# A change to a kernel

A Trainium2 kernel in raw Bass. Each change is traced through the code before it is run; then its result is given, and at the end why.

## The inputs

From the reference program:

~~~python
D_MODEL = 1024
BATCH = 1
SEQ = 512
DEPTH = 1
D_MIX = D_MODEL
ATTN_WIDTH = D_MIX // 2
SSM_WIDTH = D_MIX - ATTN_WIDTH
QK_NOPE_DIM = 128
QK_ROPE_DIM = 64
V_HEAD_DIM = 128
N_ATTN_HEADS = ATTN_WIDTH // V_HEAD_DIM
Q_RANK = D_MODEL // 4
KV_RANK = D_MODEL // 8
ROPE_THETA = 10000.0
Q_BLOCK = 128
SSM_GROUP_CH = 16
SSM_GROUPS = SSM_WIDTH // SSM_GROUP_CH
SSM_STATE = 64
DT_MIN = 1e-3
DT_MAX = 1e-1
EPS = 1e-6
SPLITS = (Q_RANK, KV_RANK, QK_ROPE_DIM, ATTN_WIDTH, SSM_WIDTH, SSM_WIDTH)
D_IN = sum(SPLITS)
DEPTH_2 = 2
HEAD_DIM = 64
N_NSA_HEADS = 8
N_NSA_KV = 2
NSA_GROUP = N_NSA_HEADS // N_NSA_KV
N_FOX_HEADS = 8
MIX_WIDTH = (N_NSA_HEADS + N_FOX_HEADS) * HEAD_DIM
N_BRANCH = 3
CMP_LEN = 32
CMP_STRIDE = 16
CMP_HIDDEN = 256
SEL_BLOCK = 64
SEL_TOPK = 16
WINDOW = 512
SEL_Q_BLOCK = 32
ROPE_THETA_2 = 500000.0
ROPE_DIMS = HEAD_DIM // 4
D_FF = 4 * D_MODEL
NORM_EPS = 1e-6
NEG_INF = -1e30
FORCED_SCORE = 1e4
NSA_Q_COLS = N_NSA_HEADS * HEAD_DIM
def setup_inputs(seed=0):
    out = dict(first_inputs(seed))
    for name, value in second_inputs(seed + 1).items():
        if name != "x":
            out[name + "_2"] = value
    return out
def setup_inputs(seed=0):
    import zlib
    import numpy as np
    out = dict(_drawn_inputs(seed))
    spreads = {}
    factors = {'s5_lam_re': 200.0,
     'b_glu': 8.0,
     'b_nsa_gate_2': 36.326,
     'cmp_pos_k_2': 8.0,
     'cmp_b1_k_2': 64.0,
     'cmp_b2_k_2': 200.0,
     'cmp_b1_v_2': 8.0,
     'cmp_b2_v_2': 6.528,
     's5_lam_im': 24.896,
     's5_log_dt': 26.168,
     's5_b_re': 34.376,
     's5_b_im': 34.432,
     's5_c_re': 34.008,
     's5_c_im': 34.472}
    for name, (base, spread) in spreads.items():
        noise = np.random.default_rng([zlib.crc32(name.encode()), seed]).standard_normal(out[name].shape)
        drawn = base * np.exp(spread * noise) if base else spread * noise
        out[name] = __import__('jax').numpy.asarray(drawn.astype(out[name].dtype))
    for name, factor in factors.items():
        out[name] = (out[name] * factor).astype(out[name].dtype)
    return out
~~~

## The kernel

This version passes the check below. Parts that the changes do not touch are left out, as marked.

~~~python
from contextlib import ExitStack
from collections import namedtuple
import numpy as np
import concourse.bass as bass
from concourse import mybir
F32 = mybir.dt.float32
F32R = mybir.dt.float32r
I32 = mybir.dt.int32
ALU = mybir.AluOpType
ACT = mybir.ActivationFunctionType
AX_X = mybir.AxisListType.X
P = 128
SEQ = 512
D = 1024
T = SEQ // P
KD = D // P
# ... lines 17 to 19 left out
WIDE = 512
G, CH, ST = 32, 16, 64
L = 8
NC = SEQ // L
NQ, GQ = 4, 8
SCALE1 = float(NOPE + ROPE1) ** -0.5
DEPTH = 2
HD = 64
# ... lines 28 to 62 left out
def constants():
# ... lines 64 to 71 left out
    c2, s2 = rope_table_2()
# ... lines 73 to 106 left out
DG = 2 * G
DQ = 2 * GQ
NK = L + 1
def one_units(a, unit, colblock, quad, t_blocks, sem):
# ... lines 111 to 113 left out
    quad("gs", [((0, 512), t_blocks(w, (c_gs, c_gs + 512)))], sem.gs_ps, T)
    quad("za", [((0, 448), t_blocks(w, (c_q, 448)))], sem.za_ps, T)
    quad("ga", [((0, 512), t_blocks(w, (c_ga, c_ga + 512)))], sem.ga_ps, T)
# ... lines 117 to 126 left out
def build(nc, a, out, first=True, second=True):
# ... lines 128 to 140 left out
    with ExitStack() as ctx:
        sem = namedtuple("Semaphores", names)(*[ctx.enter_context(nc.semaphore("s_" + n)) for n in names])
# ... lines 143 to 146 left out
        psum = ctx.enter_context(nc.psum_tensor("ps", [P, 8, 512], F32))
        ps = [psum[:, b, :] for b in range(8)]
# ... lines 149 to 153 left out
        ident, swap2 = sb("ident", P), sb("swap2", P)
# ... lines 155 to 172 left out
        BIG = sb("BIG", BIGW)
# ... lines 174 to 328 left out
        def split_lo(eng, l, j):
            u, hi, lo, whole = parts_of(l, j)
            eng.wait_ge(sem.w_hi, NSPLIT * l + j + 1)
            if j == 4 or l and j == 0:
                eng.wait_ge(sem.w_lo, NSPLIT * l + j)
# ... lines 334 to 385 left out
        def norm_evacuate(dve, v, t, low):
            g0 = R_NORM + 8 * (v - 1)
            for half in range(2):
# ... lines 389 to 391 left out
                nc.vector.tensor_tensor(
                    low[0][:, 4 * half:4 * half + 4, P * t:P * t + P],
                    ps[norm_bank(v, t, half)][:].rearrange("p (k n) -> p k n", k=4),
                    gain[:, :, None].to_broadcast([P, 4, P]), ALU.mult).then_inc(sem.x_gained, 1)
# ... lines 396 to 427 left out
        def post_factor(pool, w, t):
# ... lines 429 to 432 left out
            pool_link(nc.gpsimd.tensor_scalar(pms[:, t:t + 1], pms[:, t:t + 1], 1.0 / D, EPS, ALU.mult, ALU.add))
# ... lines 434 to 442 left out
        def post_add(dve, w, t):
            dve.wait_ge(sem.post_rstd, T * w + t + 1)
            dve.wait_ge(sem.post_y, 8 * w + order_of(w).index((t, 1)) + 1)
            nc.vector.scalar_tensor_tensor(X[:, t, :], Y[:, t, :], prstd[:, t:t + 1], X[:, t, :],
                                           ALU.mult, ALU.add).then_inc(sem.x_new, 1)
# ... lines 448 to 513 left out
        def dve_link(ins, eng=nc.vector):
            chains["dve"] += 1
            ins.then_inc(sem.dve_chain, 1)
            eng.wait_ge(sem.dve_chain, chains["dve"])
        def pool_link(ins, eng=nc.gpsimd):
            chains["pool"] += 1
            ins.then_inc(sem.pool_chain, 1)
            eng.wait_ge(sem.pool_chain, chains["pool"])
        def act_link(ins, eng=nc.scalar):
            chains["act"] += 1
            ins.then_inc(sem.act_chain, 1)
            eng.wait_ge(sem.act_chain, chains["act"])
        if first:
            GA, GS = carve(0, T, WIDE), carve(2048, T, WIDE)
            ZT = carve(4096, 4, SEQ)
            YP = carve(6144, T, WIDE)
            ZN = postg[:].rearrange("p (a n) -> p a n", a=2)
            UT = carve(9216, G, NC)
            W1 = carve(11264, DQ, P)
            M3 = carve(13312, DQ, NK * CH)
            U8 = BIG[0:NC, 11264:11264 + G * P].rearrange("p (g n) -> p g n", g=G)
            M1 = carve(15616, DQ, L * CH)
            KT = BIG[0:CH, 11264:11264 + GQ * 240].rearrange("p (g n) -> p g n", g=GQ)
            TMP = BIG[:, 17664:17664 + 1152]
            TT = carve(18816, GQ, P)
            CC, SS_ = carve(19840, DQ, NC), carve(20864, DQ, NC)
            SA, SV = carve(21888, DQ, NC), carve(22912, DQ, NC)
            B1_, B2_ = carve(23936, DQ, CH), carve(24192, DQ, CH)
            BB, BW = carve(24448, DQ, CH), carve(24704, DQ, CH)
            C1_, C2_ = carve(24960, 2, P), carve(25216, 2, P)
            CN = carve(25472, 4, P)
            AR, AI = carve(25984, NK, DG), carve(26560, NK, DG)
            WP = BIG[:, 27136:27136 + 2 * 6 * DG].rearrange("p (a n g) -> p a n g", a=2, n=6)
            YS = BIG[:, 8192:8192 + 512]
            TMP_P = BIG[:, 8704:8704 + 512]
# ... lines 549 to 554 left out
            DK = BIG[0:CH, 28400:28528].rearrange("p (g n) -> p g n", g=GQ)
# ... lines 556 to 571 left out
            swap1, turn = sb("swap1", P), sb("turn", P)
            ass, ams, ars = sb("ass", 2, T), sb("ams", T), sb("ars", 2, T)
        def one_params_dma(act):
# ... lines 575 to 578 left out
            act.dma_start(LDT, a["s5_log_dt"].rearrange("a d g -> a (d g)").to_broadcast([P, DG])).then_inc(sem.par_in, 16)
            for dst, n in ((col, "c_col"), (swap1, "c_swap1"), (turn, "c_turn")):
                act.dma_start(dst[:], a[n]).then_inc(sem.par_in, 16)
            act.dma_start(DROW, a["s5_d"][0].rearrange("(g h) -> g h", h=CH)).then_inc(sem.par_in, 16)
        def one_bc_dma(act, q):
            if q:
                act.wait_ge(sem.b_bar, q)
                act.wait_ge(sem.cT_ps, q)
            gs_ = slice(GQ * q, GQ * q + GQ)
            for d in range(2):
                re, im = (a[n][0, d, gs_].rearrange("g p h -> p g h") for n in ("s5_b_re", "s5_b_im"))
                for dst, parts in ((B1_, (re, im)), (B2_, (im, re))):
                    for o in range(2):
                        act.dma_start(dst[ST * o:ST * o + ST, GQ * d:GQ * d + GQ, :], parts[o]).then_inc(sem.bc_in, 16)
# ... lines 593 to 597 left out
        def one_pe(pe):
# ... lines 599 to 602 left out
            for i in range(2):
                nc.tensor.transpose(ps[6][:, DG * i:DG * i + DG], LAM[:, i, :], ident[0:DG, 0:DG])
            nc.tensor.transpose(ps[6][0:CH, P:P + G], DROW, ident[0:G, 0:G]).then_inc(sem.par_ps, 1)
            def natural(name, bank, m, width, done, k_from=0, k_to=KD):
                wv = block_of(name, pe, 512)
                for k in range(k_from, k_to):
                    last = nc.tensor.matmul(ps[bank][:, 0:width], HT[:, k, P * m:P * m + P], wv[:, k, 0:width],
# ... lines 610 to 630 stand in the diff
            turn_rows(pe)
            pe.wait_ge(sem.u_sb, T)
            for b in range(4):
                for g in range(8):
                    last = nc.tensor.transpose(ps[b][:, NC * g:NC * g + NC], U8[:, 8 * b + g, :], ident[0:NC, 0:NC])
                last.then_inc(sem.uT_ps, 1)
# ... lines 637 to 700 stand in the diff
            mix_pe(pe)
        def s5_pe_c(pe, q):
            pe.wait_ge(sem.bc_in, N_BC * (q + 1))
            if q:
                pe.wait_ge(sem.y_sb, q)
# ... lines 706 to 741 stand in the diff
                pe.wait_ge(sem.cT, q + 1)
                pe.wait_ge(sem.b_bar, q + 1)
                if q:
                    pe.wait_ge(sem.yp, 2 * q)
                    pe.wait_ge(sem.y_sb, q)
            else:
                pe.wait_ge(sem.tap_sb, 2 * q + 1)
            for j in range(4):
                g = 4 * b + j
                lo = ps[4][0:CH, P * j:P * j + P]
                nc.tensor.matmul(lo, BB[:, GQ + g, :], M3[:, GQ + g, CH:NK * CH], start=True, stop=True)
                nc.tensor.matmul(lo[:, P - CH:P], BB[:, g, :], M3[:, g, 0:CH], start=False, stop=True,
                                 skip_group_check=True)
                last = nc.tensor.matmul(ps[5][0:CH, 112 * j:112 * j + 112], BB[:, g, :], M3[:, g, CH:L * CH],
                                        start=True, stop=True)
            last.then_inc(sem.tap_ps, 1)
        def s5_pe_outputs(pe, q):
            pe.wait_ge(sem.toep, 128 * (q + 1))
            pe.wait_ge(sem.state, 3 * q + 3)
            for g in range(GQ):
                y = ps[5][:, NC * g:NC * g + NC]
                nc.tensor.matmul(y, TT[:, g, :], UT[:, GQ * q + g, :], start=True, stop=True)
                nc.tensor.matmul(y[:, 1:NC], M3[:, g, CH:NK * CH], SV[:, g, 0:NC - 1], start=False, stop=True,
                                 skip_group_check=True)
                last = nc.tensor.matmul(y[:, 0:NC - 1], M3[:, GQ + g, 0:L * CH], SV[:, GQ + g, 0:NC - 1][:, ::-1],
                                        start=False, stop=True, skip_group_check=True)
            last.then_inc(sem.y_ps, 1)
        def s5_pe_turn(pe, q):
            pe.wait_ge(sem.y_sb, q + 1)
            for b in range(2):
                for j in range(4):
                    g = 4 * b + j
                    last = nc.tensor.transpose(ps[4 - 2 * b][0:NC, P * j:P * j + P], YS[:, NC * g:NC * g + NC], ident[:])
                last.then_inc(sem.yT_ps, 1)
        def glu_pe(pe):
            pe.wait_ge(sem.ge, 1)
            for m in range(T):
                pe.wait_ge(sem.v1, m + 1)
                for k in range(4):
                    last = nc.tensor.transpose(ps[m][:, P * k:P * k + P], YG[:, m, P * k:P * k + P], ident[:])
# ... lines 782 to 791 left out
        def latent_pe(pe):
            wq = arrived(pe, "uq")
            pe.wait_ge(sem.turned, 4 * NQ)
            for h in range(H1):
                if h == 2:
                    pe.wait_ge(sem.yp, 2 * NQ)
# ... lines 798 to 810 left out
            for r in range(3):
                b = 6 + r % 2
                if r == 0:
                    pe.wait_ge(sem.ga, T)
# ... lines 815 to 825 left out
        def attention_pe(pe):
# ... lines 827 to 832 left out
            for u in range(NU1 + 4):
                if u < NU1:
# ... lines 835 to 837 left out
                    tok = slice(P * m, P * m + P)
# ... lines 839 to 843 left out
                if 0 <= w < NU1:
# ... lines 845 to 849 left out
                    for b in range(T):
                        last = nc.tensor.transpose(ps[3 + w % 2][:, P * b:P * b + P], PR1[:, w % 2, P * b:P * b + P], ident[:])
# ... lines 852 to 862 left out
        def mix_pe(pe):
            for i in range(8):
# ... lines 865 to 873 left out
                for k in range(4):
                    last = nc.tensor.transpose(ps[i][:, P * k:P * k + P], src[:, P * k:P * k + P], ident[:])
                last.then_inc(sem.m1ix_ps, 1)
            pe.wait_ge(sem.m1ix, 8)
            for e, (t, half) in enumerate(MIX_ORDER):
                wv = block_of(f"wo{half}", pe, 512)
                for k in range(KD):
                    last = nc.tensor.matmul(ps[in_bank(t, half)][:], HT[:, k, P * t:P * t + P], wv[:, k, :],
                                            start=(k == 0), stop=(k == KD - 1))
# ... lines 883 to 887 left out
        TT2 = nc.vector.tensor_tensor
        TS = nc.vector.tensor_scalar
        def reduce_angle(x, t1, t2):
            dve_link(TS(t1, x, 1.0 / TWO_PI, ROUND, ALU.mult, ALU.add))
            dve_link(TS(t1, t1, ROUND, None, ALU.subtract))
            for part in (PI2_A, PI2_B, PI2_C):
                dve_link(nc.vector.scalar_tensor_tensor(x, t1, -part, x, ALU.mult, ALU.add))
            dve_link(TS(t1, x, PI_SAFE, -PI_SAFE, ALU.min, ALU.max))
            dve_link(TS(t2, t1, -1.0, None, ALU.mult))
            dve_link(TT2(t2, t2, t1, ALU.max))
            return TS(t2, t2, -1.0, float(np.float32(np.pi / 2)), ALU.mult, ALU.add)
        def cmul(out_c, out_s, ac, as_, bc, bs, t1, t2):
            TT2(t1, as_, bs, ALU.mult)
            TT2(t2, as_, bc, ALU.mult)
# ... lines 902 to 904 left out
            dve_link(TT2(out_s, out_s, t2, ALU.add))
        def one_params(dve):
# ... lines 907 to 917 left out
            dve.wait_ge(sem.amp, NK)
# ... lines 919 to 925 left out
            dve_link(TT2(CRE, CRE, T2, ALU.add))
# ... lines 927 to 929 left out
            dve_link(TT2(DEN, DEN, T1, ALU.add))
# ... lines 931 to 939 left out
            while n < L:
                b = lambda v: v[:, n:n + 1, :].to_broadcast([P, n, DG])
                t1, t2 = TMP[:, 0:n * DG].rearrange("p (n g) -> p n g", g=DG), TMP[:, 512:512 + n * DG].rearrange("p (n g) -> p n g", g=DG)
                cmul(UC[:, n + 1:2 * n + 1, :], US[:, n + 1:2 * n + 1, :], UC[:, 1:n + 1, :], US[:, 1:n + 1, :], b(UC), b(US), t1, t2)
                n *= 2
            TT2(AR, UC, EA, ALU.mult)
            dve_link(TT2(AI, US, EA, ALU.mult))
            nc.vector.tensor_copy(DECAY, EA[:, L, :])
            nc.vector.tensor_copy(WP[:, 0, 0, :], UC[:, L, :])
            dve_link(nc.vector.tensor_copy(WP[:, 1, 0, :], US[:, L, :]))
            for n in range(5):
                c, s = WP[:, 0, n, :], WP[:, 1, n, :]
                cmul(WP[:, 0, n + 1, :], WP[:, 1, n + 1, :], c, s, c, s, TMP[:, 0:DG], TMP[:, DG:2 * DG])
            nc.vector.tensor_copy(T1, T1).then_inc(sem.par, 1)
# ... lines 954 to 966 stand in the diff
                n = 2 ** s
                t = TMP[:, 0:DQ * n].rearrange("p (d g n) -> p d g n", d=2, n=n)
                t2 = four(SA)[:, :, :, 0:n]
# ... lines 970 to 977 stand in the diff
            TT2(four(BB), pg(CRE, CH), four(B1_), ALU.mult)
            TT2(t, pg(CIM, CH), four(B2_), ALU.mult)
            TT2(four(BW), pg(CRE, CH), four(B2_), ALU.mult)
            dve_link(TT2(t2, pg(CIM, CH), four(B1_), ALU.mult))
            TT2(four(BB), four(BB), t, ALU.add)
            dve_link(TT2(four(BW), four(BW), t2, ALU.subtract))
            TS(BW.rearrange("p g n -> p (g n)"), BW.rearrange("p g n -> p (g n)"), col[:, 2:3], None, ALU.mult)\
                .then_inc(sem.b_bar, 1)
# ... lines 986 to 1039 stand in the diff
                dve.wait_ge(sem.st_sb, 2 * q + d + 1)
                TT2(flat(SV, d), flat(CC, d), flat(SA, d), ALU.mult)
                dve.wait_ge(sem.turn_ps, 4 * q + d + 1)
                dve_link(TT2(ps[2 + d][:], ps[2 + d][:], flat(SS_, d), ALU.mult))
                TT2(flat(SV, d), flat(SV, d), ps[2 + d][:], ALU.add).then_inc(sem.turned, 1)
                dve.wait_ge(sem.turned, 4 * q + d + 1)
            def scans(d):
                for g in range(GQ):
                    dg = G * d + GQ * q + g
                    last = nc.vector.tensor_tensor_scan(SA[:, GQ * d + g, :], DECAY[:, dg:dg + 1].to_broadcast([P, NC]),
                                                        SV[:, GQ * d + g, :], 0.0, ALU.mult, ALU.add)
                last.then_inc(sem.state, 1)
            turn_back(0)
# ... lines 1053 to 1062 stand in the diff
                TT2(flat(SV, d), flat(CC, d), flat(SA, d), ALU.mult)
                dve_link(TT2(ps[2 + d][:], ps[2 + d][:], flat(SS_, d), ALU.mult))
                TT2(flat(SV, d), flat(SV, d), ps[2 + d][:], ALU.subtract).then_inc(sem.turned, 1)
                dve.wait_ge(sem.turned, 4 * q + d + 3)
            nc.vector.tensor_copy(DK[:, 0, 0:1], DK[:, 0, 0:1]).then_inc(sem.state, 1)
        def s5_outputs(act, q):
            for b in range(2):
                act.wait_ge(sem.yT_ps, 2 * q + b + 1)
                src = ps[4 - 2 * b][0:NC, :].rearrange("p (g m i n) -> p i m g n", g=4, m=T, i=2)
                for i in range(2):
                    c = CH * (GQ * q + 4 * b)
                    dst = YP[NC * i:NC * i + NC, :, c:c + 4 * CH].rearrange("p m (g n) -> p m g n", g=4)
                    last = nc.scalar.activation(dst, src[:, i, :, :, :], ACT.Copy)
                last.then_inc(sem.yp, 1)
        def one_dve(dve):
            norm_scale(dve, 0, 0)
            norm_scale(dve, 0, 1)
            for t in range(T):
                norm_evacuate_one(nc.vector, dve, t, 0)
# ... lines 1082 to 1094 stand in the diff
            dve_link(nc.vector.tensor_copy(ANG[:, 1, :].rearrange("p (i c) -> p i c", i=L), POS.rearrange("p (c i) -> p i c", i=L)))
            dve_link(TS(ang, ANG[:, 1, :], col[:, 0:1], None, ALU.mult))
            reduce_angle(ang, ROT[:, 0, :], ROT[:, 1, :]).then_inc(sem.angle, 1)
# ... lines 1098 to 1100 left out
            for r in range(3):
# ... lines 1102 to 1106 left out
                TT2(raw, ROT[:, r % 2, :], ps[b][:], ALU.add).then_inc(sem.rope_done, 1)
# ... lines 1108 to 1110 left out
            for m in range(T):
# ... lines 1112 to 1114 left out
                TT2(GTMP[:, m % 2, :], ps[4 + m][:], BGLU, ALU.add).then_inc(sem.glu_x, 1)
# ... lines 1116 to 1146 left out
            for m in range(T):
                dve.wait_ge(sem.mixer_rstd, T + m + 1)
                nc.vector.scalar_tensor_tensor(O1[:, m, :], O1[:, m, :], ars[:, 1, m:m + 1], GA[:, m, :], ALU.mult, ALU.mult)\
# ... lines 1150 to 1153 left out
        def mix1_copy(dve, i, m, row, k0):
            dve.wait_ge(sem.m1ix_ps, i + 1)
            dst = HT[:, k0:k0 + 4, :].rearrange("p k (c i) -> p k i c", i=L)[:, :, 2 * m:2 * m + 2, :]
# ... lines 1157 to 1163 left out
        def one_act(act, post_gain):
# ... lines 1165 to 1172 left out
            for k in range(NK):
# ... lines 1174 to 1183 left out
            def turned_c(q):
                act.wait_ge(sem.cT_ps, q + 1)
                if q:
# ... lines 1187 to 1194 stand in the diff
                        act.wait_ge(sem.toep, 128 * q)
                    nc.scalar.activation(W1[:, 4 * b:4 * b + 4, :], ps[b % 2][:].rearrange("p (g n) -> p g n", g=4), ACT.Copy)\
                        .then_inc(sem.w1T, 1)
            def states_out(q):
                for d in range(2):
                    act.wait_ge(sem.st_ps, 2 * q + d + 1)
                    nc.scalar.activation(SA[:, GQ * d:GQ * d + GQ, :], ps[d][:].rearrange("p (g c) -> p g c", g=GQ), ACT.Copy)\
                        .then_inc(sem.st_sb, 1)
            def taps_out(q, b):
                act.wait_ge(sem.tap_ps, 2 * q + b + 1)
                r = slice(4 * b, 4 * b + 4)
# ... lines 1206 to 1208 left out
            def toeplitz(q):
                act.wait_ge(sem.taps, q + 1)
                if q:
                    act.wait_ge(sem.y_ps, q)
                for i in range(L):
                    c = CH * (L - 1 - i)
                    act.dma_start(TT[CH * i:CH * i + CH, :, :], KT[:, :, c:c + P]).then_inc(sem.toep, 16)
            def outputs(q):
                act.wait_ge(sem.y_ps, q + 1)
                nc.scalar.activation(YS, ps[5][:], ACT.Copy).then_inc(sem.y_sb, 1)
            def gs(m):
                act.wait_ge(sem.gs_ps, m + 1)
# ... lines 1221 to 1230 stand in the diff
                nc.scalar.activation(JUNK_Z[:, 0:128], src[:, 256:384], ACT.Square, accum_out=zss[:, 1:2]).then_inc(sem.za_sq, 1)
                act.wait_ge(sem.za_sq, m + 1)
                if m >= 2:
                    act.wait_ge(sem.znT_ps, m - 1)
                nc.scalar.activation(z[:, 384:448], src[:, 384:448], ACT.Copy)
                nc.scalar.activation(z[:, 448:512], src[:, 384:448], ACT.Copy)
                act.wait_ge(sem.za_rstd, m + 1)
                nc.scalar.activation(z[:, 0:256], src[:, 0:256], ACT.Copy, scale=zrs[:, m, 0:1])
# ... lines 1239 to 1245 stand in the diff
                last.then_inc(sem.znT, 1)
            turned_c(0)
# ... lines 1248 to 1301 stand in the diff
            act.wait_ge(sem.yp, 2 * NQ)
            nc.scalar.activation(YG, YP, ACT.Gelu_apprx_tanh).then_inc(sem.ge, 1)
            for h in range(H1):
# ... lines 1305 to 1334 left out
                act.wait_ge(sem.mixer_sq, T + m)
                nc.scalar.activation(JUNK1, O1[:, m, :], ACT.Square, accum_out=ass[:, 1, m:m + 1]).then_inc(sem.mixer_sq, 1)
            mix_to_norm_act(act, 0, mixed(0), HL_IN, lambda i: split_hi(act, 0, i))
# ... lines 1338 to 1360 stand in the diff
                    pool_link(nc.gpsimd.tensor_scalar(ams[:, m:m + 1], ass[:, o, m:m + 1], 1.0 / WIDE, EPS, ALU.mult, ALU.add))
                    nc.gpsimd.tensor_tensor(ars[:, o, m:m + 1], ams[:, m:m + 1], neghalf[:, 0:1], ALU.pow).then_inc(sem.mixer_rstd, 1)
            mix_to_norm_pool(pool, 0, HL_IN, lambda: [split_lo(pool, 0, j) for j in range(4)])
# ... lines 1364 to 1369 left out
        def q_of(kind, h, t):
            tok = slice(P * t, P * t + P)
# ... lines 1372 to 1386 left out
        def two_pe(pe, l):
# ... lines 1388 to 1392 left out
            def wide_product(bank, j, low, tok=slice(0, SEQ)):
                w = split(pe, l, j)
                for k in range(KD):
                    last = product(bank[:, tok], [v[:, P * k:P * k + P] for v in w],
                                   [v[:, k, tok] for v in (HT_R, low[1])], k == 0, k == KD - 1)
                return last
            def natural(n, t, name, width):
                bank_free(n)
                for k in range(KD):
                    w = split(pe, l, (0 if name == "n1" else 12) + k // 2)
                    if name != "n1":
                        w = [v.rearrange("p (k c) -> p k c", c=512) for v in w]
                    x = [v[:, k, P * t:P * t + P] for v in (HT_R, HL_IN[1])]
                    last = product(proj_bank(n)[:, 0:width], x, [v[:, k % 2, :] for v in w], k == 0, k == KD - 1)
                last.then_inc(sem.proj, 1)
# ... lines 1408 to 1439 left out
            def forget_transpose():
# ... lines 1441 to 1443 left out
                for t in range(T):
                    last = nc.tensor.transpose(ps[7][0:8, P * t:P * t + P], gf[:, t, NGATE:NGATE + 8], ident[:])
# ... lines 1446 to 1456 left out
            def cmp_transpose(t):
# ... lines 1458 to 1460 left out
                for g in range(KVG):
                    last = nc.tensor.transpose(ps[5][:, P * g:P * g + P], CP[:, g, :], ident[:])
# ... lines 1463 to 1475 left out
            for n in range(4):
                pe.wait_ge(sem.hT, 8 * v + 2 * n + 2)
                natural(n, n, "n1", 288)
# ... lines 1479 to 1498 left out
            for n in range(12, 16):
                natural(n, n - 12, "n2", 512)
# ... lines 1501 to 1562 left out
            for e, (t, half) in enumerate(MIX_ORDER):
                if e == 1:
                    pe.wait_ge(sem.o_sb, NH * (l + 1))
                for k in range(KD):
                    pe.wait_ge(sem.mixT_lo, KD * l + k + 1)
# ... lines 1568 to 1769 left out
        def two_dve(dve, l):
# ... lines 1771 to 1774 left out
            def rotate(m):
# ... lines 1776 to 1778 left out
                if m < 2:
                    dst = (ksT, kwT)[m]
                    for g in range(KVG):
                        for o in range(2):
                            a_, b_ = slice(HD * g, HD * g + HD), slice(HD * o, HD * o + HD)
# ... lines 1784 to 1804 left out
            def cmp_softmax(t):
# ... lines 1806 to 1819 left out
                nc.vector.tensor_tensor(pv, pv, csum[:, :, None].to_broadcast([P, NH, 32]), ALU.mult).then_inc(sem.cs_p, 1)
# ... lines 1821 to 1841 left out
            nc.vector.tensor_tensor_scan(ffc[:], ones[0:8, 0:1].to_broadcast([8, SEQ]), ffz[:], 0.0, ALU.mult, ALU.add).then_inc(sem.ff_cum, 1)
# ... lines 1843 to 1865 left out
            def masked_least(u, o):
# ... lines 1867 to 1870 left out
                nc.vector.tensor_tensor_reduce(s_bank(u, o)[:, 0:w], s_bank(u, o)[:, 0:w], tri[:, SEQ - w:SEQ], 1.0,
                                               3.0e38, ALU.add, ALU.min, mn[:, i:i + 1]).then_inc(sem.s_masked, 1)
# ... lines 1873 to 1883 left out
            def mixed_rows(group):
                dve.wait_ge(sem.o_ps, NU2 * l + last_unit(group) + 1)
                dst, src = HL_MIX[0][:, group, :], o_bank(group)[:]
                if group < NH // 2:
                    nc.vector.tensor_tensor(dst, src, CO[:, group, :], ALU.add).then_inc(sem.o_sb, 1)
# ... lines 1889 to 1952 left out
        def two_pool(pool, l):
# ... lines 1954 to 1984 left out
            def mix_lo(k):
                pool.wait_ge(sem.mixT_hi, KD * l + k + 1)
# ... lines 1987 to 2045 left out
        def turn_rows(pe):
            pe.wait_ge(sem.rows_in, N_ROWS)
            nc.tensor.transpose(ps[4][:, 0:ROWS], rows[:], ident[:]).then_inc(sem.cols_ps, 1)
# ... lines 2049 to 2115 left out
        def _(act):
            act.dma_start(ident[:], a["c_ident"]).then_inc(sem.consts_in, 16)
            def post_gain(w, src):
                if w:
                    act.wait_ge(sem.post_y, 8 * w)
                act.dma_start(postg[:], src.to_broadcast([P, D])).then_inc(sem.postgain_in, 16)
# ... lines 2122 to 2134 left out
        def _(pe):
            pe.wait_ge(sem.consts_in, 16)
            pe.wait_ge(sem.const_set, 6)
            if first:
                pe.wait_ge(sem.rows_in, N_ROWS1)
                nc.tensor.transpose(ps[7][:, 0:R_NORM], rows1[:], ident[0:R_NORM, 0:R_NORM]).then_inc(sem.cols_ps, 1)
# ... lines 2141 to 2186 left out
~~~

## The check

Each version is built for the chip and then run in the instruction-level simulator with its race detector on. The run must end, and the outputs must be finite and agree with the reference within bounds. A version can fail by a data race, a semaphore race, a deadlock, NaN or inf, wrong values, a read of memory that it has not written, or a refusal by the build. The simulator fills memory that was never written with NaN and refuses most reads of bytes that still belong to an earlier tile. The race detector takes semaphore waits and drains, with what follows from them, as order. Queue order serves between TensorE's matmuls and transposes, except in the row-tile case below; on another engine it does not order a compute instruction's write after an earlier compute instruction's read, whatever the distance. It also counts as data races, when nothing orders them, two engines on one PSUM bank and 32-partition quadrant, reads included; two matmuls from different row tiles of one tiling mode into one bank and quadrant; and two Pool instructions in which different Q7 cores both read or both write the same 16 partitions, the cores being counted from each operand's start partition. A wait on an engine's compute instruction covers its earlier compute instructions. Most reads of SBUF or PSUM bytes last written under another tensor's name are refused, padding included.

## Change 1, to the kernel above

~~~diff
--- before.py
+++ after.py
@@ -610,21 +610,29 @@
                                             start=(k == 0), stop=(k == KD - 1))
                 if k_to == KD:
                     last.then_inc(done, 1)
-            def gs(m, *part):
-                if m >= 2:
+            def gs(m, k_from=0, k_to=KD):
+                if m >= 2 and k_from == 0:
                     pe.wait_ge(sem.gs, m - 1)
-                natural("gs", 6 + m % 2, m, 512, sem.gs_ps, *part)
-            def za(m, *part):
-                if m < 2:
-                    pe.wait_ge(sem.gs, m + 3)
-                else:
-                    pe.wait_ge(sem.znT, m - 1)
-                natural("za", 6 + m % 2, m, 448, sem.za_ps, *part)
+                natural("gs", 6 + m % 2, m, 512, sem.gs_ps, k_from, k_to)
+            def za(m, k_from=0, k_to=KD):
+                if k_from == 0:
+                    if m < 2:
+                        pe.wait_ge(sem.gs, m + 3)
+                    else:
+                        pe.wait_ge(sem.znT, m - 1)
+                natural("za", 6 + m % 2, m, 448, sem.za_ps, k_from, k_to)
             def zT(m):
                 pe.wait_ge(sem.zn, m + 1)
                 for k in range(4):
                     last = nc.tensor.transpose(ps[6 + m % 2][:, P * k:P * k + P], ZN[:, m % 2, P * k:P * k + P], ident[:])
                 last.then_inc(sem.znT_ps, 1)
+            def ga(m, k_from=0, k_to=KD):
+                if k_from == 0:
+                    if m < 2:
+                        pe.wait_ge(sem.znT, m + 3)
+                    else:
+                        pe.wait_ge(sem.ga, m - 1)
+                natural("ga", 6 + m % 2, m, 512, sem.ga_ps, k_from, k_to)
             for m in range(T):
                 natural("u", m, m, 512, sem.u_ps)
             s5_pe_c(pe, 0)
@@ -637,64 +645,76 @@
             pe.wait_ge(sem.par_exp, 1)
             gs(0)
             pe.wait_ge(sem.uT, 4)
-            s5_pe_front(pe, 0)
-            gs(1)
+            s5_pe_front(pe, 0, 0)
+            gs(1, 0, 4)
+            s5_pe_front(pe, 0, 1)
+            gs(1, 4, 6)
             s5_pe_states(pe, 0)
             s5_pe_taps(pe, 0, 0)
+            gs(1, 6, 7)
             s5_pe_taps(pe, 0, 1)
-            gs(2, 0, 4)
-            s5_pe_minus_i(pe, 0, 1)
+            gs(1, 7, 8)
+            s5_pe_minus_i(pe, 0, 1, 0)
+            s5_pe_minus_i(pe, 0, 1, 1)
+            gs(2)
             s5_pe_outputs(pe, 0)
+            s5_pe_front(pe, 1, 0)
             s5_pe_c(pe, 1)
+            s5_pe_front(pe, 1, 1)
             s5_pe_turn(pe, 0)
-            gs(2, 4)
-            gs(3)
-            za(0)
-            s5_pe_front(pe, 1)
+            gs(3, 0, 2)
             s5_pe_states(pe, 1)
+            gs(3, 2, 8)
+            za(0, 0, 4)
             s5_pe_taps(pe, 1, 0)
+            za(0, 4, 5)
+            s5_pe_taps(pe, 1, 1)
+            za(0, 5, 6)
+            s5_pe_minus_i(pe, 1, 1, 0)
+            s5_pe_minus_i(pe, 1, 1, 1)
+            za(0, 6, 8)
+            za(1, 0, 6)
+            s5_pe_outputs(pe, 1)
+            s5_pe_front(pe, 2, 0)
+            s5_pe_c(pe, 2)
+            s5_pe_front(pe, 2, 1)
+            s5_pe_turn(pe, 1)
+            za(1, 6, 8)
             zT(0)
-            s5_pe_taps(pe, 1, 1)
-            za(1, 0, 4)
-            s5_pe_minus_i(pe, 1, 1)
-            s5_pe_outputs(pe, 1)
-            s5_pe_c(pe, 2)
-            s5_pe_turn(pe, 1)
-            za(1, 4)
+            s5_pe_states(pe, 2)
             za(2)
             zT(1)
-            pe.wait_ge(sem.znT, 2)
-            natural("ga", 7, 0, 512, sem.ga_ps)
-            s5_pe_front(pe, 2)
-            s5_pe_states(pe, 2)
+            za(3, 0, 1)
             s5_pe_taps(pe, 2, 0)
+            za(3, 1, 2)
+            s5_pe_taps(pe, 2, 1)
+            za(3, 2, 3)
+            s5_pe_minus_i(pe, 2, 1, 0)
+            s5_pe_minus_i(pe, 2, 1, 1)
+            za(3, 3, 8)
             zT(2)
-            s5_pe_taps(pe, 2, 1)
-            pe.wait_ge(sem.znT, 3)
-            natural("za", 6, 3, 448, sem.za_ps, 0, 4)
-            s5_pe_minus_i(pe, 2, 1)
+            ga(0, 0, 2)
             s5_pe_outputs(pe, 2)
+            s5_pe_front(pe, 3, 0)
             s5_pe_c(pe, 3)
+            s5_pe_front(pe, 3, 1)
             s5_pe_turn(pe, 2)
-            natural("za", 6, 3, 448, sem.za_ps, 4)
-            pe.wait_ge(sem.ga, 1)
-            natural("ga", 7, 1, 512, sem.ga_ps)
-            pe.wait_ge(sem.zn, 4)
-            for k in range(4):
-                last = nc.tensor.transpose(ps[6][:, P * k:P * k + P], ZN[:, 1, P * k:P * k + P], ident[:])
-            last.then_inc(sem.znT_ps, 1)
-            pe.wait_ge(sem.ga, 2)
-            natural("ga", 7, 2, 512, sem.ga_ps)
-            s5_pe_front(pe, 3)
+            ga(0, 2, 4)
+            zT(3)
             s5_pe_states(pe, 3)
+            ga(0, 4, 8)
+            ga(1, 0, 6)
             s5_pe_taps(pe, 3, 0)
+            ga(1, 6, 7)
             s5_pe_taps(pe, 3, 1)
-            pe.wait_ge(sem.znT, 4)
-            natural("ga", 6, 3, 512, sem.ga_ps, 0, 4)
-            s5_pe_minus_i(pe, 3, 1)
+            ga(1, 7, 8)
+            s5_pe_minus_i(pe, 3, 1, 0)
+            s5_pe_minus_i(pe, 3, 1, 1)
+            ga(2)
             s5_pe_outputs(pe, 3)
-            natural("ga", 6, 3, 512, sem.ga_ps, 4)
+            ga(3, 0, 2)
             s5_pe_turn(pe, 3)
+            ga(3, 2, 8)
             latent_pe(pe)
             glu_pe(pe)
             attention_pe(pe)
@@ -706,36 +726,36 @@
             for j in range(4):
                 last = nc.tensor.transpose(ps[5][:, P * j:P * j + P], CN[:, j, :], ident[:])
             last.then_inc(sem.cT_ps, 1)
-        def s5_pe_front(pe, q):
-            pe.wait_ge(sem.m1, 2 * q + 2)
+        def s5_pe_front(pe, q, d):
+            pe.wait_ge(sem.m1, 2 * q + d + 1)
             if q:
                 pe.wait_ge(sem.st_sb, 2 * q)
-            for b in range(4):
-                if b >= 2:
+            for b in (2 * d, 2 * d + 1):
+                if d:
                     pe.wait_ge(sem.w1T, 4 * q + b - 1)
                 for j in range(4):
                     last = nc.tensor.transpose(ps[b % 2][:, P * j:P * j + P], M1[:, 4 * b + j, :], ident[:])
                 last.then_inc(sem.m1T_ps, 1)
-        def s5_pe_minus_i(pe, q, r):
+        def s5_pe_minus_i(pe, q, r, d):
+            if r == 0:
+                pe.wait_ge(sem.st_sb, 2 * q + d + 1)
+                if q:
+                    pe.wait_ge(sem.yp, 2 * q)
+            else:
+                pe.wait_ge(sem.state, 3 * q + d + 1)
+                pe.wait_ge(sem.turned, 4 * q + d + 1)
+            nc.tensor.matmul(ps[2 + d][:], turn[:], SA[:, GQ * d:GQ * d + GQ, :].rearrange("p g c -> p (g c)"),
+                             start=True, stop=True).then_inc(sem.turn_ps, 1)
+        def s5_pe_states(pe, q):
             for d in range(2):
-                if r == 0:
-                    pe.wait_ge(sem.st_sb, 2 * q + d + 1)
-                    if q:
-                        pe.wait_ge(sem.yp, 2 * q)
-                else:
-                    pe.wait_ge(sem.state, 3 * q + d + 1)
-                    pe.wait_ge(sem.turned, 4 * q + d + 1)
-                nc.tensor.matmul(ps[2 + d][:], turn[:], SA[:, GQ * d:GQ * d + GQ, :].rearrange("p g c -> p (g c)"),
-                                 start=True, stop=True).then_inc(sem.turn_ps, 1)
-        def s5_pe_states(pe, q):
-            pe.wait_ge(sem.w1T, 4 * (q + 1))
-            for d in range(2):
+                pe.wait_ge(sem.w1T, 4 * q + 3 + d)
                 for g in range(GQ):
                     u = UT[:, GQ * q + g, :]
                     last = nc.tensor.matmul(ps[d][:, NC * g:NC * g + NC], W1[:, GQ * d + g, :], u[:, ::-1] if d else u,
                                             start=True, stop=True)
                 last.then_inc(sem.st_ps, 1)
-            s5_pe_minus_i(pe, q, 0)
+            for d in range(2):
+                s5_pe_minus_i(pe, q, 0, d)
         def s5_pe_taps(pe, q, b):
             if b == 0:
                 pe.wait_ge(sem.m3, 2 * q + 2)
@@ -954,13 +974,16 @@
             dve.wait_ge(sem.par, 1)
         def by_group(v, q, d):
             return v[:, :, G * d + GQ * q:G * d + GQ * q + GQ].rearrange("p k g -> p g k")
-        def s5_prepare(dve, q):
+        def by_state(q):
             def pg(v, width):
                 w = v.rearrange("p (d g) -> p d g", d=2)[:, :, GQ * q:GQ * q + GQ]
                 return w[:, :, :, None].to_broadcast([P, 2, GQ, width])
-            four = lambda v: v.rearrange("p (d g) n -> p d g n", d=2)
+            return pg
+        four = lambda v: v.rearrange("p (d g) n -> p d g n", d=2)
+        def s5_phases(dve, q):
+            pg = by_state(q)
             if q:
-                dve.wait_ge(sem.state, 3 * q)
+                dve.wait_ge(sem.m1, 2 * q + 2)
             nc.vector.memset(CC[:, :, 0:1], 1.0)
             dve_link(nc.vector.memset(SS_[:, :, 0:1], 0.0))
             for s in range(6):
@@ -970,8 +993,11 @@
                 wc, ws = pg(WP[:, 0, s, :], n), pg(WP[:, 1, s, :], n)
                 cmul(four(CC)[:, :, :, n:2 * n], four(SS_)[:, :, :, n:2 * n], four(CC)[:, :, :, 0:n], four(SS_)[:, :, :, 0:n],
                      wc, ws, t, t2)
+        def s5_weights(dve, q):
+            pg = by_state(q)
             dve.wait_ge(sem.bc_in, N_BC * (q + 1))
             if q:
+                dve.wait_ge(sem.state, 3 * q)
                 dve.wait_ge(sem.tap_ps, 2 * q)
             t = TMP[:, 0:DQ * CH].rearrange("p (d g n) -> p d g n", d=2, n=CH)
             t2 = TMP[:, 512:512 + DQ * CH].rearrange("p (d g n) -> p d g n", d=2, n=CH)
@@ -986,54 +1012,40 @@
             dve.wait_ge(sem.b_bar, q + 1)
             if q:
                 dve.wait_ge(sem.m1T_ps, 4 * q)
-            dve_link(s5_inputs(nc.vector, dve_link, q, 0, TMP[:, 0:GQ * P], GQ))
-            s5_inputs(nc.vector, dve_link, q, 1, TMP[:, 0:GQ // 2 * P], GQ // 2).then_inc(sem.m1, 1)
-            dve.wait_ge(sem.m1, 2 * q + 2)
-        def s5_inputs(eng, link, q, d, temp, n, first_group=0):
+            for d in range(2):
+                s5_inputs(q, d).then_inc(sem.m1, 1)
+                dve.wait_ge(sem.m1, 2 * q + d + 1)
+        def s5_inputs(q, d):
             step = slice(L - 1, None, -1) if d == 0 else slice(0, L)
-            b_ = slice(GQ * d + first_group, GQ * d + first_group + n)
+            b_ = slice(GQ * d, GQ * d + GQ)
             m = M1[:, b_, :].rearrange("p g (k n) -> p g k n", n=CH)
-            t = temp.rearrange("p (g k n) -> p g k n", g=n, n=CH)
-            ar, ai = (by_group(v, q, d)[:, first_group:first_group + n, step][:, :, :, None].to_broadcast([P, n, L, CH]) for v in (AR, AI))
-            bb, bw = (v[:, b_, None, :].to_broadcast([P, n, L, CH]) for v in (BB, BW))
-            eng.tensor_tensor(m, ar, bb, ALU.mult)
-            link(eng.tensor_tensor(t, ai, bw, ALU.mult))
-            last = eng.tensor_tensor(M1[:, b_, :].rearrange("p g n -> p (g n)"), M1[:, b_, :].rearrange("p g n -> p (g n)"),
-                                     temp, ALU.add)
-            return last
+            t = TMP[:, 0:GQ * P].rearrange("p (g k n) -> p g k n", g=GQ, n=CH)
+            ar, ai = (by_group(v, q, d)[:, :, step][:, :, :, None].to_broadcast([P, GQ, L, CH]) for v in (AR, AI))
+            bb, bw = (v[:, b_, None, :].to_broadcast([P, GQ, L, CH]) for v in (BB, BW))
+            TT2(m, ar, bb, ALU.mult)
+            dve_link(TT2(t, ai, bw, ALU.mult))
+            return TT2(M1[:, b_, :].rearrange("p g n -> p (g n)"), M1[:, b_, :].rearrange("p g n -> p (g n)"),
+                       TMP[:, 0:GQ * P], ALU.add)
         def s5_taps_basis(dve, q):
             dve.wait_ge(sem.uT_ps, 4)
             if q:
                 dve.wait_ge(sem.y_ps, q)
             dve.wait_ge(sem.cT, q + 1)
-            dve_link(s5_powers(nc.vector, dve_link, q, 0, TMP[:, 0:GQ * NK * CH], GQ))
-            s5_powers(nc.vector, dve_link, q, 1, TMP[:, 0:GQ // 2 * NK * CH], GQ // 2).then_inc(sem.m3, 1)
-            dve.wait_ge(sem.m3, 2 * q + 2)
-        def s5_powers(eng, link, q, d, temp, n, first_group=0):
+            for d in range(2):
+                s5_powers(q, d).then_inc(sem.m3, 1)
+                dve.wait_ge(sem.m3, 2 * q + d + 1)
+        def s5_powers(q, d):
             step = slice(0, NK) if d == 0 else slice(NK - 1, None, -1)
-            b_ = slice(GQ * d + first_group, GQ * d + first_group + n)
+            b_ = slice(GQ * d, GQ * d + GQ)
             m = M3[:, b_, :].rearrange("p g (k n) -> p g k n", n=CH)
-            t = temp.rearrange("p (g k n) -> p g k n", g=n, n=CH)
-            ar, ai = (by_group(v, q, d)[:, first_group:first_group + n, step][:, :, :, None].to_broadcast([P, n, NK, CH]) for v in (AR, AI))
-            c1, c2 = (v[:, d, :].rearrange("p (g n) -> p g n", g=GQ)[:, first_group:first_group + n, None, :].to_broadcast([P, n, NK, CH])
+            t = TMP[:, 0:GQ * NK * CH].rearrange("p (g k n) -> p g k n", g=GQ, n=CH)
+            ar, ai = (by_group(v, q, d)[:, :, step][:, :, :, None].to_broadcast([P, GQ, NK, CH]) for v in (AR, AI))
+            c1, c2 = (v[:, d, :].rearrange("p (g n) -> p g n", g=GQ)[:, :, None, :].to_broadcast([P, GQ, NK, CH])
                       for v in (C1_, C2_))
-            eng.tensor_tensor(m, ar, c1, ALU.mult)
-            link(eng.tensor_tensor(t, ai, c2, ALU.mult))
-            last = eng.tensor_tensor(M3[:, b_, :].rearrange("p g n -> p (g n)"), M3[:, b_, :].rearrange("p g n -> p (g n)"),
-                                     temp, ALU.add)
-            return last
-        def s5_pool_inputs(pool, q):
-            pool.wait_ge(sem.b_bar, q + 1)
-            if q:
-                pool.wait_ge(sem.m1T_ps, 4 * q)
-            s5_inputs(nc.gpsimd, pool_link, q, 1, TMP_P, GQ // 2, GQ // 2).then_inc(sem.m1, 1)
-        def s5_pool_powers(pool, q):
-            pool.wait_ge(sem.cT, q + 1)
-            pool.wait_ge(sem.uT_ps, 4)
-            if q:
-                pool.wait_ge(sem.y_ps, q)
-            s5_powers(nc.gpsimd, pool_link, q, 1, SV.rearrange("p g c -> p (g c)")[:, 0:GQ // 2 * NK * CH], GQ // 2, GQ // 2)\
-                .then_inc(sem.m3, 1)
+            TT2(m, ar, c1, ALU.mult)
+            dve_link(TT2(t, ai, c2, ALU.mult))
+            return TT2(M3[:, b_, :].rearrange("p g n -> p (g n)"), M3[:, b_, :].rearrange("p g n -> p (g n)"),
+                       TMP[:, 0:GQ * NK * CH], ALU.add)
         def s5_main(dve, q):
             flat = lambda v, d: v[:, GQ * d:GQ * d + GQ, :].rearrange("p g c -> p (g c)")
             def turn_back(d):
@@ -1053,10 +1065,10 @@
             scans(0)
             dve_link(TT2(DK, ident[0:CH, None, 0:CH].to_broadcast([CH, GQ, CH]),
                          DT_[:, GQ * q:GQ * q + GQ, None].to_broadcast([CH, GQ, CH]), ALU.mult))
+            turn_back(1)
+            scans(1)
             dve.wait_ge(sem.tap_sb, 2 * q + 2)
             TT2(KT[:, :, P - CH:P], KT[:, :, P - CH:P], DK, ALU.add).then_inc(sem.taps, 1)
-            turn_back(1)
-            scans(1)
             for d in range(2):
                 dve.wait_ge(sem.state, 3 * q + d + 1)
                 dve.wait_ge(sem.turn_ps, 4 * q + d + 3)
@@ -1082,13 +1094,15 @@
                 if t + 2 < T:
                     norm_scale(dve, 0, t + 2)
             one_params(dve)
-            s5_prepare(dve, 0)
+            s5_phases(dve, 0)
+            s5_weights(dve, 0)
             copy_cols(dve)
             s5_taps_basis(dve, 0)
             for q in range(NQ):
                 s5_main(dve, q)
                 if q + 1 < NQ:
-                    s5_prepare(dve, q + 1)
+                    s5_weights(dve, q + 1)
+                    s5_phases(dve, q + 1)
                     s5_taps_basis(dve, q + 1)
             dve.wait_ge(sem.pos_in, 32)
             ang = ANG[:, 0, :]
@@ -1187,8 +1201,8 @@
                     act.wait_ge(sem.m3, 2 * q)
                 nc.scalar.activation(C1_.rearrange("p a n -> p (a n)"), ps[5][:, 0:256], ACT.Copy, scale=col[:, 3:4])
                 nc.scalar.activation(C2_.rearrange("p a n -> p (a n)"), ps[5][:, 256:512], ACT.Copy, scale=-1.0).then_inc(sem.cT, 1)
-            def weights_turned(q):
-                for b in range(4):
+            def weights_turned(q, d):
+                for b in (2 * d, 2 * d + 1):
                     act.wait_ge(sem.m1T_ps, 4 * q + b + 1)
                     if q and b == 0:
                         act.wait_ge(sem.st_ps, 2 * q)
@@ -1221,10 +1235,10 @@
                 nc.scalar.activation(GS[:, m, :], ps[6 + m % 2][:], ACT.Silu).then_inc(sem.gs, 1)
             def ga(m):
                 act.wait_ge(sem.ga_ps, m + 1)
-                nc.scalar.activation(GA[:, m, :], ps[6 if m == 3 else 7][:], ACT.Silu).then_inc(sem.ga, 1)
+                nc.scalar.activation(GA[:, m, :], ps[6 + m % 2][:], ACT.Silu).then_inc(sem.ga, 1)
             def za(m):
                 act.wait_ge(sem.za_ps, m + 1)
-                src, z = ps[6 + (m % 2 if m < 3 else 0)], ZN[:, m % 2, :]
+                src, z = ps[6 + m % 2], ZN[:, m % 2, :]
                 if m:
                     act.wait_ge(sem.za_rstd, m)
                 act_link(nc.scalar.activation(JUNK_Z[:, 0:256], src[:, 0:256], ACT.Square, accum_out=zss[:, 0:1]))
@@ -1239,7 +1253,7 @@
                 nc.scalar.activation(z[:, 256:384], src[:, 256:384], ACT.Copy, scale=zrs[:, m, 1:2]).then_inc(sem.zn, 1)
             def zT(m):
                 act.wait_ge(sem.znT_ps, m + 1)
-                src = ps[6 + (m % 2 if m < 3 else 0)]
+                src = ps[6 + m % 2]
                 for k in range(4):
                     last = nc.scalar.activation(ZT[:, k, P * m:P * m + P], src[:, P * k:P * k + P], ACT.Copy,
                                                 scale=cols[:, R_QN + k:R_QN + k + 1] if k < 3 else 1.0)
@@ -1248,54 +1262,58 @@
             for b in range(4):
                 act.wait_ge(sem.uT_ps, b + 1)
                 nc.scalar.activation(UT[:, 8 * b:8 * b + 8, :], ps[b][:].rearrange("p (g c) -> p g c", g=8), ACT.Copy).then_inc(sem.uT, 1)
+            weights_turned(0, 0)
             gs(0)
-            weights_turned(0)
-            gs(1)
+            weights_turned(0, 1)
             states_out(0)
             taps_out(0, 0)
             taps_out(0, 1)
+            gs(1)
             toeplitz(0)
+            gs(2)
             outputs(0)
+            weights_turned(1, 0)
             turned_c(1)
+            weights_turned(1, 1)
             s5_outputs(act, 0)
-            gs(2)
+            states_out(1)
             gs(3)
-            za(0)
-            weights_turned(1)
-            states_out(1)
             taps_out(1, 0)
-            zT(0)
             taps_out(1, 1)
             toeplitz(1)
+            za(0)
             outputs(1)
+            weights_turned(2, 0)
             turned_c(2)
+            weights_turned(2, 1)
             s5_outputs(act, 1)
             za(1)
+            zT(0)
+            states_out(2)
             za(2)
             zT(1)
-            ga(0)
-            weights_turned(2)
-            states_out(2)
             taps_out(2, 0)
-            zT(2)
             taps_out(2, 1)
             toeplitz(2)
+            za(3)
+            zT(2)
             outputs(2)
+            weights_turned(3, 0)
             turned_c(3)
+            weights_turned(3, 1)
             s5_outputs(act, 2)
-            za(3)
-            ga(1)
             zT(3)
+            states_out(3)
+            ga(0)
             post_gain(0, a["post_norm_g"])
-            ga(2)
-            weights_turned(3)
-            states_out(3)
             taps_out(3, 0)
             taps_out(3, 1)
             toeplitz(3)
+            ga(1)
+            ga(2)
             outputs(3)
+            s5_outputs(act, 3)
             ga(3)
-            s5_outputs(act, 3)
             act.wait_ge(sem.state, 3 * NQ)
             act.dma_start(POS, a["positions"].to_broadcast([P, SEQ])).then_inc(sem.pos_in, 16)
             act.dma_start(BGLU, a["b_glu"].to_broadcast([P, WIDE])).then_inc(sem.pos_in, 16)
@@ -1338,23 +1356,13 @@
         def one_pool(pool):
             for t in range(T):
                 norm_rstd(pool, 0, t)
-            s5_pool_inputs(pool, 0)
-            s5_pool_powers(pool, 0)
             def za(m):
                 pool.wait_ge(sem.za_sq, m + 1)
                 pool_link(nc.gpsimd.tensor_scalar(zms[:, 0:1], zss[:, 0:1], 1.0 / Q_RANK, EPS, ALU.mult, ALU.add))
                 pool_link(nc.gpsimd.tensor_scalar(zms[:, 1:2], zss[:, 1:2], 1.0 / KV_RANK, EPS, ALU.mult, ALU.add))
                 nc.gpsimd.tensor_tensor(zrs[:, m, :], zms, neghalf[:, 0:2], ALU.pow).then_inc(sem.za_rstd, 1)
-            s5_pool_inputs(pool, 1)
-            za(0)
-            s5_pool_powers(pool, 1)
-            za(1)
-            s5_pool_inputs(pool, 2)
-            za(2)
-            s5_pool_powers(pool, 2)
-            za(3)
-            s5_pool_inputs(pool, 3)
-            s5_pool_powers(pool, 3)
+            for m in range(T):
+                za(m)
             for o in range(2):
                 for m in range(T):
                     pool.wait_ge(sem.mixer_sq, T * o + m + 1)
~~~

### Trace

1. Hunks in order.
- PE helpers: `gs`, `za` and the new `ga` take a k range; banks `6 + m % 2`; semaphores gs, znT, ga.
- PE schedule: front halves move ahead of and behind `s5_pe_c`; projection pieces spread between S5 steps.
- `s5_pe_front(pe, q, d)`: per-half m1 wait, banks 0 and 1. `s5_pe_minus_i` takes d, banks 2 and 3. `s5_pe_states` waits w1T per half, banks 0 and 1.
- DVE: `s5_prepare` splits into `s5_phases` (CC, SS_, TMP, SA) and `s5_weights` (BB, BW, M1). M1 and M3 are built wholly on DVE, so the Pool parts go.
- `s5_main`: `turn_back(1)` and `scans(1)` move ahead of the tap_sb wait.
- `one_dve`: for q = 0 phases then weights; afterwards weights(q+1) then phases(q+1).
- ACT: `weights_turned(q, d)`, banks of `ga`, `za` and `zT`, new order. Pool: only `za`.

2. Projection banks. Does each tenant of 6 and 7 leave before the next? `gs(2)` on bank 6 waits gs 1; `gs(3)` on 7 waits gs 2; `za(0)` waits gs 3, `za(1)` gs 4. `zT(0)` waits zn 1, whose ACT producer has read bank 6. `za(2)` waits znT 1, `za(3)` znT 2, `ga(0)` znT 3, `ga(1)` znT 4, `ga(2)` ga 1, `ga(3)` ga 2. ACT reads `ps[6 + m % 2]` in each case. A piece with `k_from` above 0 adds into a bank begun by the first piece, with `start=(k == 0)`, and no other bank 6 or 7 writer of the same parity stands between the pieces. The split at `gs(1, 0, 4)`, `(4, 6)`, `(6, 7)`, `(7, 8)` covers k 0 to 7 once. Sound.

3. Is there a cycle between PE and ACT? For q = 1, PE issues `s5_pe_front(pe, 1, 0)`, `s5_pe_c(pe, 1)`, `s5_pe_front(pe, 1, 1)`. The last waits w1T 4 + 2 - 1 = 5. ACT issues `weights_turned(1, 0)` (needs m1T_ps 5 and 6), `turned_c(1)` (needs cT_ps 2), `weights_turned(1, 1)`. Each supply stands ahead of its demand. At the end, `ga(0)` needs znT 3, from ACT `zT(2)`, which follows `za(3)`; PE finishes `za(3, 3, 8)` and `zT(2)` before `ga(0, 0, 2)`. The caller of `one_bc_dma` is not printed, so its place cannot be checked. No cycle shows in the printed lines.

4. Counts of m1 and m3. Previously DVE and Pool each added one for half 1. Now DVE adds one per d, so after quarter q both stand at 2q+2. The front waits `2 * q + d + 1`; taps wait m3 `2 * q + 2`. Both agree, and with one incrementing engine each count names one instruction. The removed Pool code also used SV as scratch; that use is gone with its waits.

5. Reuse of CC and SS_. `s5_phases(q+1)` rewrites them; `s5_main(q)` read them. `s5_weights(dve, q + 1)` waits `sem.state, 3 * q` in its own numbering, that is 3(q+1) for the finished quarter, and the third increment follows the last products on DVE. The `turned` waits there cover the final subtractions as well. That reuse is closed by the state wait.

6. Scratch in `s5_phases`. The unchanged line is `t2 = four(SA)[:, :, :, 0:n]`, and `cmul` writes it with `TT2(t2, as_, bc, ALU.mult)`. The loop `for s in range(6)` gives n = 1, 2, 4, 8, 16, 32, so on the last trip columns 0 to 31 of all 16 rows of SA (`DQ = 16`, `NC = 64`) are scratch. Who else writes SA? ACT: `nc.scalar.activation(SA[:, GQ * d:GQ * d + GQ, :], ps[d][:]...)` in `states_out`. Question: what puts the scratch writes for quarter q before that ACT write?

7. q = 0. `s5_phases(dve, 0)` precedes `s5_weights(dve, 0)`, whose M1 results release m1. ACT writes SA only after m1, transposes, w1T, matmuls and st_ps. The dve_link waits inside `cmul` put the scratch before m1, so this trip is ordered.

8. q = 1, after `s5_main(dve, 0)`. DVE now runs `s5_weights(dve, 1)`, which raises m1 to 3 and then 4, and only then `s5_phases(dve, 1)`, whose wait is `dve.wait_ge(sem.m1, 2 * q + 2)` = 4, on its own count. From m1 on, the other engines go:
- PE front(1, 0) waits m1 3 and st_sb 2; front(1, 1) waits m1 4 and w1T 5, 6.
- ACT `weights_turned(1, ...)` waits m1T_ps 5 to 8 and gives w1T 5 to 8.
- PE `s5_pe_states(pe, 1)` waits `w1T, 4 * q + 3 + d` = 7, 8 and gives st_ps 3, 4.
- ACT `states_out(1)` waits `st_ps, 2 * q + d + 1` = 3, 4 and writes SA.
Nothing in the chain waits for a `dve_chain` count of the phases or for m3 4.

9. Could another instruction in queue order supply it? Before `s5_pe_states(pe, 1)`, PE has `s5_pe_c(pe, 1)` (bc_in, y_sb 1), `s5_pe_turn(pe, 0)` (y_sb 1), and `gs(3, 0, 2)` (gs 2, plus whatever weight arrival `block_of` asks for). Before `states_out(1)`, ACT has `outputs(0)` (y_ps 1), `turned_c(1)` (cT_ps 2, m3 2), and `s5_outputs(act, 0)` (yT_ps). The value m3 2 belongs to quarter 0. The first signal that follows phases(1) is m3 3 from `s5_taps_basis(dve, 1)`; on PE m3 4 is asked for by `s5_pe_taps`, which comes after `s5_pe_states`. No edge exists.

10. The other direction: does DVE's scratch follow ACT's write? Phases(1) waits m1 4 only; st_sb 3 is first awaited in `turn_back(0)` of `s5_main(dve, 1)`, later. So the ACT write of SA[:, 0:8, 0:64] and the DVE writes of SA[:, 0:16, 0:n], with DVE's reads of them, are unordered both ways. PE's read of SA in `s5_pe_minus_i(pe, 1, 0, 0)` waits only for st_sb and is unordered with DVE's scratch writes too. The same holds for q = 2 and 3.

11. Remaining places. TMP is shared by weights, phases and basis, all DVE, with linked products. In `s5_main` the earlier `scans(1)` writes SA half 1 after turned 4q+2, which follows turn_ps 4q+2, so PE has read it. Moving the tap_sb wait later leaves it ahead of the KT add. Banks 2 and 3 are rewritten by `s5_pe_minus_i(pe, q, 1, d)` after `turned, 4 * q + d + 1`. These close.

12. Weighing. One fault stands: moving `s5_phases(q+1)` behind the m1 release leaves its SA scratch unordered with `states_out(q+1)`. The missing edge is independent of timing, so the detector should report it at quarter 1, ahead of any value comparison; wrong states could follow but would be met later. The forecast is a data race on SA between VectorE and ScalarE, or with TensorE's read.

Verdict before the run: it fails with a data race (chance of passing: 4 in 100).

### Result

The version failed with a data race.

~~~text
RaceCondition: Single-core race (core 0)
WRITE(BIG) without proper synchronization with prior op READ(BIG) which is DVE instruction #219, but this WRITE is only synchronized with DVE instructions through #211.
Prior Instruction I-13533 : DVE TensorTensor out=[dt.float32@BIG_set+20865:[[28672, 128], [64, 16]]] in=[dt.float32@BIG_set+20865:[[28672, 128], [64, 16]], dt.float32@BIG_set+21888:[[28672, 128], [64, 16]]] op=AluOpType.add  update:S[s_dve_chain]++1
Current Instruction I-1896 : ACT Activation wait:S[s_st_ps]>=3 out=[dt.float32@BIG_set+21888:[[28672, 128], [1, 512]]] in=[dt.float32@ps_set:[[4096, 128], [1, 512]], 0, 1, 0] func=ActivationFunctionType.Copy  update:S[s_st_sb]++1
~~~

## Trying a fix

Steps 6, 8 and 9 found this. ACT `states_out(1)` (`s_st_ps` >= 3) writes SA at BIG 21888; DVE #219 reads that scratch, but ACT is ordered only through #211. Moving `t2` to TMP's upper half keeps `s5_phases` behind m1.

~~~diff
--- before.py
+++ after.py
@@ -990,5 +990,5 @@
                 n = 2 ** s
                 t = TMP[:, 0:DQ * n].rearrange("p (d g n) -> p d g n", d=2, n=n)
-                t2 = four(SA)[:, :, :, 0:n]
+                t2 = TMP[:, 512:512 + DQ * n].rearrange("p (d g n) -> p d g n", d=2, n=n)
                 wc, ws = pg(WP[:, 0, s, :], n), pg(WP[:, 1, s, :], n)
                 cmul(four(CC)[:, :, :, n:2 * n], four(SS_)[:, :, :, n:2 * n], four(CC)[:, :, :, 0:n], four(SS_)[:, :, :, 0:n],
~~~

With `n` at most 32, `t` fills TMP columns 0 to 511 and `t2` 512 to 1023, inside 1152. The m1 wait covers the preceding reads of TMP, and the closing link in `cmul` covers each trip. SA is then left to `states_out` and the scans. The remaining risks are an alias of TMP in left-out lines at quarter 0 and a second schedule fault that the race hid; both seem small. Chance of passing: 86 in 100.

The patched version passed the check.

The pass confirms that taking `t2` out of SA leaves `states_out` free of the race, with the new schedule whole; the patched version was not run on a chip. The patch cures the fault, adds no wait and gives up no part of the change. "The m1 wait covers the preceding reads of TMP" is false for quarter 0: that wait stands under `if q:`, and there `dve.wait_ge(sem.par, 1)` serves. No other printed place needs mending.

## Why change 1 failed

The check and its message give the deciding rule: accesses by two engines to the same bytes, at least one of them a write, need an order that follows from semaphore waits or drains. Before the change, `s5_prepare` ran the phases ahead of the m1 increments, so the chain from m1 to `states_out` ordered the scratch too.

A chip is exposed too: the Trainium skill's page "Trainium Architecture — The Big Picture" says that unsynced concurrent access to one memory is a real hazard, so scratch and states could overwrite each other. Not run.

The trace in hindsight. Steps 6, 8 and 9 decided it, and they hold.

Step 10 is false in "waits only for st_sb": for q = 1, `s5_pe_minus_i(pe, 1, 0, 0)` waits `st_sb` 3 and also `yp` 2. That value comes from `s5_outputs(act, 0)` and gives no order against the phases, so the finding stands.

Step 3 left the caller of `one_bc_dma` open; the patched version, which keeps the schedule, passes, so no deadlock showed there. Step 9 left unseen arrival waits in `block_of`; the message settles this for the ACT write, which it reports as not ordered after the DVE read. Step 10's further race, with TensorE's read, is not named by the message; the patch moves the scratch out of SA, so the patched version lacks it.

To carry over. When a phase of work is moved behind the increment that releases other engines, list its scratch buffers as well as its results, and check that waits or drains, with what follows from them, still order each use against every access of the same bytes by another engine where either one writes.
